# A change to a kernel

A Trainium2 kernel in Tile. Each change is traced through the code before it is run; then its result is given, and at the end why.

## The inputs

From the reference program:

~~~python
D_MODEL = 2048
BATCH = 1
SEQ = 256
DEPTH = 1
GRID_W = 64
CTX_LEN = 256
N_MOD = 9
D_FF = 5504
A_HEADS = 8
A_HEAD_DIM = 128
A_DIM = A_HEADS * A_HEAD_DIM
A_CHUNK = 128
ROWS_PER_CHUNK = A_CHUNK // GRID_W
SSD_HEADS = 16
SSD_HEAD_DIM = 64
SSD_DIM = SSD_HEADS * SSD_HEAD_DIM
SSD_GROUPS = 2
SSD_HPG = SSD_HEADS // SSD_GROUPS
SSD_STATE = 128
SSD_CHUNK = 128
CONV_W = 5
XBC_DIM = SSD_DIM + 2 * SSD_GROUPS * SSD_STATE
MIX_DIM = A_DIM + SSD_DIM
IN_COLS = 2 * A_DIM + SSD_DIM + XBC_DIM + 2 * SSD_HEADS
EPS = 1e-6
kernel_name = 'hybrid_gmlp_ssd_macaron_prefix_block'
_first_inputs = setup_inputs
_narrow_inputs = setup_inputs
~~~

The reference program's inputs, by name, type and shape:

~~~text
x: float32 [1, 256, 2048]
c: float32 [1, 2048]
ctx: float32 [1, 256, 2048]
c_ctx: float32 [2048]
w_mod: float32 [1, 2048, 18432]
b_mod: float32 [1, 18432]
norm_ffn1: float32 [1, 2048]
ffn1_w_gate: float32 [1, 2048, 5504]
ffn1_w_up: float32 [1, 2048, 5504]
ffn1_w_down: float32 [1, 5504, 2048]
norm_mix: float32 [1, 2048]
w_in: float32 [1, 2048, 4640]
conv_w: float32 [1, 5, 1536]
conv_b: float32 [1, 1536]
dt_bias: float32 [1, 2, 16]
a_log: float32 [1, 2, 16]
d_skip: float32 [1, 16]
ssd_norm_g: float32 [1, 1024]
gmlp_norm_g: float32 [1, 1024]
gmlp_norm_b: float32 [1, 1024]
gmlp_w_s: float32 [1, 8, 128, 128]
gmlp_b_s: float32 [1, 8, 128]
w_out: float32 [1, 2048, 2048]
norm_ffn2: float32 [1, 2048]
ffn2_w_gate: float32 [1, 2048, 5504]
ffn2_w_up: float32 [1, 2048, 5504]
ffn2_w_down: float32 [1, 5504, 2048]
norm_final: float32 [2048]
~~~

## The kernel

This version passes the check below.

~~~python
from collections import deque
from contextlib import ExitStack
import concourse.bass as bass
import concourse.tile as tile
from concourse import mybir
from concourse.masks import make_identity
from concourse._compat import with_exitstack
F32 = mybir.dt.float32
F32R = mybir.dt.float32r
AF = mybir.ActivationFunctionType
ALU = mybir.AluOpType
PSUM = bass.MemoryType.PSUM
P = 128
D = 2048
KT = D // P
KP = KT // 2
DFF = 5504
FT = DFF // P
TX = 256
T = 512
A_DIM = 1024
SSD = 1024
NH = 16
EPS = 1e-6
O1 = 2048
O2 = 3072
O3 = 4608
NSLOT = 70
@with_exitstack
def tile_block(ctx: ExitStack, tc: tile.TileContext, a, out: bass.AP):
    nc = tc.nc
    cp = ctx.enter_context(tc.tile_pool(name="cp", bufs=1))
    sp = ctx.enter_context(tc.tile_pool(name="sp", bufs=NSLOT))
    rp = ctx.enter_context(tc.tile_pool(name="rp", bufs=7))
    wp = ctx.enter_context(tc.tile_pool(name="wp", bufs=3))
    gp = ctx.enter_context(tc.tile_pool(name="gp", bufs=4, space=PSUM))
    dp = ctx.enter_context(tc.tile_pool(name="dp", bufs=2, space=PSUM))
    mp = ctx.enter_context(tc.tile_pool(name="mp", bufs=2, space=PSUM))
    count = [0]
    def uid(s):
        count[0] += 1
        return f"{s}_{count[0]}"
    def slot(shape, dt=F32, n="s"):
        return sp.tile(shape, dt, tag="slot", name=uid(n))
    def const(shape, n, dt=F32):
        return cp.tile(shape, dt, tag=n, name=n)
    def small(t, src):
        nc.gpsimd.dma_start(t, src)
    def raw(shape, src):
        t = rp.tile(shape, F32, tag="raw", name=uid("raw"))
        nc.sync.dma_start(t, src)
        return t
    def split(src, shape):
        hi = wp.tile(shape, F32R, tag="hi", name=uid("hi"))
        lo = wp.tile(shape, F32R, tag="lo", name=uid("lo"))
        nc.scalar.copy(hi, src)
        nc.vector.tensor_tensor(lo, src, hi.bitcast(F32), op=ALU.subtract)
        return hi, lo
    def loaded(shape, src):
        return lambda: split(raw(shape, src), shape)
    def loaded1(w, k0, nk, c0, n):
        def f():
            wr = raw([P, nk, n], krows(w, k0, nk, c0, n))
            res = []
            for i in range(nk):
                h, l = slot([P, n], F32R, n="wh"), slot([P, n], F32R, n="wl")
                nc.scalar.copy(h, wr[:, i, :])
                nc.vector.tensor_tensor(l, wr[:, i, :], h.bitcast(F32), op=ALU.subtract)
                res.append((h, l))
            return res
        return f
    def bank():
        return gp.tile([P, 512], F32, tag="gu", name=uid("gu"))
    def dbank():
        return dp.tile([P, 512], F32, tag="dn", name=uid("dn"))
    def mbank():
        return mp.tile([P, 512], F32, tag="mi", name=uid("mi"))
    def mm3(ps, w, x, first, last):
        wh, wl = w
        xh, xl = x
        nc.tensor.matmul(ps, lhsT=wh, rhs=xh, start=first, stop=False)
        nc.tensor.matmul(ps, lhsT=wh, rhs=xl, start=False, stop=False)
        nc.tensor.matmul(ps, lhsT=wl, rhs=xh, start=False, stop=last)
    def krows(w, k0, nk, c0, n):
        return w[k0 * P:(k0 + nk) * P, c0:c0 + n].rearrange("(k p) n -> p k n", p=P)
    tt = nc.vector.tensor_tensor
    stt = nc.vector.scalar_tensor_tensor
    ts = nc.vector.tensor_scalar
    act = nc.scalar.activation
    ptt = nc.gpsimd.tensor_tensor
    bias_bc = const([P, 32], "bias_bc")
    small(bias_bc, a["dt_bias"].rearrange("o d h -> o (d h)").partition_broadcast(P))
    alog_bc = const([P, 32], "alog_bc")
    small(alog_bc, a["a_log"].rearrange("o d h -> o (d h)").partition_broadcast(P))
    dsk = const([P, NH], "dsk")
    small(dsk, a["d_skip"].partition_broadcast(P))
    cv = const([P, 2, KT], "cv")
    nc.sync.dma_start(cv[:, 0, :], a["c"].rearrange("b (p j) -> (b p) j", j=KT))
    nc.sync.dma_start(cv[:, 1, :], a["c_ctx"].rearrange("(p j) -> p j", j=KT))
    xin = {}
    for q in range(4):
        for i in range(4):
            t = slot([P, 512], n="xin")
            src = (a["x"] if i < 2 else a["ctx"])[0]
            nc.sync.dma_start(t, src[(i % 2) * P:(i % 2 + 1) * P, q * 512:(q + 1) * 512])
            xin[i, q] = t
    v1 = slot([P, P], n="v1")
    v2 = slot([P, P], n="v2")
    v3 = slot([P, P], n="v3")
    off = {}
    n1 = 0
    for n, k in (("norm_ffn1", 16), ("norm_mix", 16), ("norm_ffn2", 16), ("conv_b", 12)):
        nc.sync.dma_start(v1[n1:n1 + k, :], a[n].rearrange("o (r q) -> (o r) q", q=P))
        off[n] = n1
        n1 += k
    nc.sync.dma_start(v1[n1:n1 + 8, :], a["gmlp_b_s"].rearrange("o h q -> (o h) q"))
    off["gmlp_b_s"] = n1
    n1 += 8
    nc.sync.dma_start(v2[0:60, :], a["conv_w"].rearrange("o w (r q) -> (o w r) q", q=P))
    bm = a["b_mod"].rearrange("o (r q) -> (o r) q", q=P)
    nc.sync.dma_start(v2[60:76, :], bm[128:144, :])
    nc.sync.dma_start(v3, bm[0:128, :])
    ident = const([P, P], "ident")
    make_identity(nc, ident)
    ones = const([P, P], "ones")
    nc.gpsimd.memset(ones, 1.0)
    sc = const([P, KT, 32], "sc")
    nc.gpsimd.memset(sc, 0.0)
    act(sc[:, :, 0:2].rearrange("p j v -> p v j"), cv, AF.Silu)
    def mask(n, step, mult, op):
        m = const([P, P], n)
        nc.gpsimd.affine_select(
            out=m, in_=ones, compare_op=op, fill=0.0, base=0,
            pattern=[[step, P]], channel_multiplier=mult,
        )
        return m
    LE = mask("LE", 1, -1, ALU.is_ge)
    LT = mask("LT", 1, -1, ALU.is_gt)
    GE = mask("GE", -1, 1, ALU.is_ge)
    GT = mask("GT", -1, 1, ALU.is_gt)
    tasks = []
    side = deque()
    credit = [0.0]
    def add(load, mm, steps=0, budget=0.0):
        tasks.append([load, mm, [], steps, budget])
    def then(f):
        tasks[-1][2].append(f)
    def work(budget):
        credit[0] = min(credit[0], 3.0) + budget
        while side and credit[0] > 0:
            cost, f = side.popleft()
            credit[0] -= cost
            f()
    def staged(items, lag=1):
        for t in range(len(items) + lag * (max(len(i) for i in items) - 1)):
            for j in range(len(items)):
                if j <= t and (t - j) % lag == 0 and (t - j) // lag < len(items[j]):
                    side.append(items[j][(t - j) // lag])
    def run():
        ready = deque()
        n = 0
        for t in range(len(tasks)):
            while n < len(tasks) and n <= t + 2:
                ready.append(tasks[n][0] and tasks[n][0]())
                n += 1
            load, mm, after, steps, budget = tasks[t]
            mm(ready.popleft())
            for f in after:
                f()
            step(steps)
            work(budget)
    XT = [slot([P, 2, TX], n="xt") for _ in range(KP)]
    XC = [slot([P, 2, TX], n="xc") for _ in range(KP)]
    def xpair(kp, v):
        return (XT if v == 0 else XC)[kp]
    def xcol(k, v):
        return xpair(k // 2, v)[:, k % 2, :]
    def rstd(r, src, n):
        ts(r, src, 1.0 / n, EPS, op0=ALU.mult, op1=ALU.add)
        act(r, r, AF.Sqrt)
        nc.vector.reciprocal(r, r)
    def rstd_rows(sums, nt):
        st = {}
        def total():
            ps = mbank()
            for j, pieces in enumerate(sums()):
                for i, x in enumerate(pieces):
                    nc.tensor.matmul(ps[:, j:j + 1], lhsT=x, rhs=ones[:, 0:1], start=(i == 0), stop=(i == len(pieces) - 1))
            st["ps"] = ps
        def root():
            r = slot([P, nt], n="r")
            rstd(r, st["ps"][:, 0:nt], D)
            dg = st["dg"] = slot([P, nt, P], n="dg")
            tt(dg, ident.unsqueeze(1).broadcast_to([P, nt, P]), r.unsqueeze(2).broadcast_to([P, nt, P]), op=ALU.mult)
        def spread():
            ps = mbank()
            nc.tensor.matmul(ps[:, 0:nt * P], lhsT=ones, rhs=st["dg"], start=True, stop=True)
            R = st["R"] = slot([P, nt * P], n="R")
            nc.scalar.copy(R, ps[:, 0:nt * P])
        return st, [(0.0, total), (1.0, root), (0.0, spread)]
    acc = []
    for kp in range(KP):
        for v in range(2):
            ps = bank()
            for k in range(2):
                for i in range(2):
                    kx = 2 * kp + k
                    nc.tensor.transpose(ps[:, k * TX + i * P:k * TX + (i + 1) * P],
                                        xin[2 * v + i, kx // 4][:, (kx % 4) * P:(kx % 4 + 1) * P], ident)
            x = xpair(kp, v)
            (nc.vector.tensor_copy if kp % 2 == 0 or v == 0 else nc.scalar.copy)(x, ps.rearrange("p (k t) -> p k t", k=2))
            sq = slot([P, 2, TX], n="sq")
            act(sq, x, AF.Square)
            if kp == 0:
                acc.append(sq)
            else:
                (ptt if v else tt)(acc[v], acc[v], sq, op=ALU.add)
    hh, hl = [], []
    def h_new():
        hh.clear()
        hl.clear()
        for _ in range(KT):
            hh.append(slot([P, T], F32R, n="hh"))
            hl.append(slot([P, T], F32R, n="hl"))
    def modulated(kp, vs, R, G, S, mul):
        st = {}
        a0, a1 = vs[0] * TX, (vs[-1] + 1) * TX
        def scale():
            for v in vs:
                st[v] = slot([P, 2, TX], n="xr")
                mul(st[v], xpair(kp, v), R(v).unsqueeze(1).broadcast_to([P, 2, TX]), op=ALU.mult)
        def affine():
            for i in range(2):
                k = 2 * kp + i
                t = st["t", i] = slot([P, a1 - a0], n="t")
                for v in vs:
                    act(t[:, v * TX - a0:(v + 1) * TX - a0], st[v][:, i, :], AF.Identity, scale=G(k, v), bias=S(k, v))
        def parts():
            for i in range(2):
                k = 2 * kp + i
                t, h = st["t", i], hh[k][:, a0:a1]
                nc.vector.tensor_copy(h, t)
                tt(hl[k][:, a0:a1], t, h.bitcast(F32), op=ALU.subtract)
        return [(0.0, scale), (0.1, affine), (1.06 * len(vs), parts)]
    vt = const([P, n1 + 76 + P], "vt")
    def small_turn():
        vps = mbank()
        nc.tensor.transpose(vps[:, 0:n1], v1[0:n1, :], ident[0:n1, 0:n1])
        nc.tensor.transpose(vps[:, 128:204], v2[0:76, :], ident[0:76, 0:76])
        nc.tensor.transpose(vps[:, 256:384], v3, ident)
        nc.vector.tensor_copy(vt[:, 0:n1], vps[:, 0:n1])
        nc.vector.tensor_copy(vt[:, n1:n1 + 76], vps[:, 128:204])
        nc.vector.tensor_copy(vt[:, n1 + 76:], vps[:, 256:384])
    def vec(n, j, k=1):
        return vt[:, off[n] + j:off[n] + j + k]
    def convw(w, j):
        return vt[:, n1 + w * 12 + j:n1 + w * 12 + j + 1]
    def bmod(part, t, n):
        s = part * KT + t
        s = n1 + 76 + s if s < 128 else n1 + 60 + s - 128
        return vt[:, s:s + n]
    wmod = a["w_mod"][0].rearrange("(p j) n -> p j n", j=KT)
    MOD = [const([P, KT, 2 if p_ < 5 else 1], f"mod{p_}") for p_ in range(9)]
    def mod_load(part, tp, j0):
        n0 = part * D + tp * 256
        return wmod[:, j0:j0 + 4, n0:n0 + 256]
    def gemv(ps, w, j0):
        for i in range(4):
            nc.tensor.matmul(
                ps[32 * i:32 * i + 32, :], lhsT=sc[:, j0 + i, :], rhs=w(i),
                start=(j0 == 0), stop=(j0 == KT - 4),
            )
    def mod_take(ps, parts):
        st = {}
        def copy():
            st["m"] = slot([P, 512], n="m")
            nc.vector.tensor_copy(st["m"], ps)
        def turn():
            pt = mbank()
            for i in range(4):
                nc.tensor.transpose(pt[:, i * P:(i + 1) * P], st["m"][:, i * P:(i + 1) * P], ident)
            for i, (part, tp) in enumerate(parts):
                dst = MOD[part][:, 2 * tp:2 * tp + 2, :]
                nc.vector.tensor_reduce(
                    out=dst,
                    in_=pt[:, i * 256:(i + 1) * 256].rearrange("p (t g w) -> p t w g", g=4, w=32)[:, :, 0:2, :],
                    axis=mybir.AxisListType.X, op=ALU.add,
                )
                tt(dst, dst, bmod(part, 2 * tp, 2).unsqueeze(2).broadcast_to([P, 2, 2]), op=ALU.add)
        return copy, turn
    def scale_of(part, n, k0=0, k1=KT):
        m = MOD[part][:, k0:k1, :]
        stt(m, m, 1.0, vec(n, k0, k1 - k0).unsqueeze(2).broadcast_to([P, k1 - k0, m.shape[2]]),
            op0=ALU.add, op1=ALU.mult)
    def column(part):
        return lambda k, v: MOD[part][:, k, v:v + 1]
    def background():
        todo = [((p_, tp), (p_, tp + 1)) for p_ in (2, 3, 4) for tp in range(0, KP, 2)]
        late = deque()
        for parts in todo:
            ps = mbank()
            for i, (p_, tp) in enumerate(parts):
                for j0 in range(0, KT, 4):
                    w = raw([P, 4, 256], mod_load(p_, tp, j0))
                    gemv(ps[:, i * 256:(i + 1) * 256], lambda x: w[:, x, :], j0)
                    if late:
                        late.popleft()()
                    yield
            copy, turn = mod_take(ps, parts)
            copy()
            late.append(turn)
            if parts[0] == (2, KP - 2):
                late.popleft()()
                ts(MOD[2], MOD[2], 0.5, None, op0=ALU.mult)
        late.popleft()()
        scale_of(4, "norm_mix")
        for p_ in (6, 7, 5, 8):
            for q in range(4):
                acc = slot([P, 512], n="macc")
                n0 = p_ * D + q * 512
                for j0 in range(0, KT, 2):
                    w = raw([P, 2, 512], wmod[:, j0:j0 + 2, n0:n0 + 512])
                    for i in range(2):
                        s = sc[:, j0 + i, 0:1]
                        if j0 + i == 0:
                            ts(acc, w[:, 0, :], s, None, op0=ALU.mult)
                        else:
                            stt(acc, w[:, i, :], s, acc, op0=ALU.mult, op1=ALU.add)
                    if late:
                        late.popleft()()
                    yield
                def total(p_=p_, q=q, acc=acc):
                    ps = mbank()
                    for i in range(4):
                        nc.tensor.matmul(ps[:, i:i + 1], lhsT=acc[:, i * P:(i + 1) * P], rhs=ones[:, 0:1],
                                         start=True, stop=True)
                    tt(MOD[p_][:, 4 * q:4 * q + 4, 0], ps[:, 0:4], bmod(p_, 4 * q, 4), op=ALU.add)
                late.append(total)
        late.popleft()()
        ts(MOD[8], MOD[8], 0.5, None, op0=ALU.mult)
        scale_of(7, "norm_ffn2")
    bg = background()
    def step(n=1):
        for _ in range(n):
            next(bg, None)
    wg, wu, wd = (a["ffn1_w_" + n][0] for n in ("gate", "up", "down"))
    h_new()
    N0 = 3
    def first_mods(kp):
        ps = mbank()
        for i, part in enumerate((1, 0)):
            for j0 in range(0, KT, 4):
                w = raw([P, 4, 256], mod_load(part, kp, j0))
                gemv(ps[:, i * 256:(i + 1) * 256], lambda x: w[:, x, :], j0)
        return mod_take(ps, ((1, kp), (0, kp)))
    take = first_mods(0)
    R0, pieces = rstd_rows(lambda: [[acc[j // 2][:, i, (j % 2) * P:(j % 2 + 1) * P] for i in range(2)] for j in range(4)], 4)
    def first_h(kp, take):
        scale, affine, parts = modulated(
            kp, (0, 1), lambda v: R0["R"][:, v * TX:(v + 1) * TX], column(1), column(0), ptt)
        take[0]()
        scale[1]()
        take[1]()
        scale_of(1, "norm_ffn1", 2 * kp, 2 * kp + 2)
        affine[1]()
        parts[1]()
    pieces[0][1]()
    small_turn()
    for cost, f in pieces[1:]:
        f()
    first_h(0, take)
    first_h(1, first_mods(1))
    g0 = []
    def first_cols(kp, n, w):
        def mm(hl_):
            hi, lo = hl_
            if not g0:
                g0.extend([bank() for _ in range(4)] + [dbank() for _ in range(2)])
            for i in range(2):
                k = 2 * kp + i
                for t in range(N0):
                    c = slice(t * P, (t + 1) * P)
                    mm3(g0[n * N0 + t], (hi[:, i, c], lo[:, i, c]), (hh[k], hl[k]), k == 0, k == KT - 1)
        add(loaded([P, 2, N0 * P], krows(w, 2 * kp, 2, 0, N0 * P)), mm)
    def gated(dst, g, u):
        s = slot([P, T], n="sg")
        act(s, g, AF.Silu)
        tt(s, s, u, op=ALU.mult)
        h = slot([P, T], F32R, n="ah")
        l = slot([P, T], F32R, n="al")
        nc.scalar.copy(h, s)
        tt(l, s, h.bitcast(F32), op=ALU.subtract)
        dst.append((h, l))
    for kp in range(KP):
        for n, w in enumerate((wg, wu)):
            first_cols(kp, n, w)
        if kp + 2 < KP:
            then(lambda kp=kp: first_h(kp + 2, first_mods(kp + 2)))
    def pair(m, dst, steps):
        ps = {}
        def unit(n, w, k0):
            def mm(hl_):
                hi, lo = hl_
                if k0 == 0:
                    ps[n] = [bank(), bank()]
                for i in range(4):
                    k = k0 + i
                    for t in range(2):
                        c = slice(t * P, (t + 1) * P)
                        mm3(ps[n][t], (hi[:, i, c], lo[:, i, c]), (hh[k], hl[k]), k == 0, k == KT - 1)
            add(loaded([P, 4, 256], krows(w, k0, 4, m * P, 256)), mm, steps)
        for n, w in enumerate((wg, wu)):
            for k0 in range(0, KT, 4):
                unit(n, w, k0)
        for t in range(2):
            then(lambda t=t: gated(dst, ps[0][t], ps[1][t]))
    def down(m0, n, act_t, vs, after=lambda dg: None, steps=1, budget=0.0):
        a0, a1 = vs[0] * TX, (vs[-1] + 1) * TX
        def fold(d, ps):
            for v in vs:
                x = xcol(d, v)
                stt(x, ps[:, v * TX:(v + 1) * TX], MOD[2][:, d, v:v + 1], x, op0=ALU.mult, op1=ALU.add)
        def unit(dg, st, f0, fn):
            def mm(hl_):
                hi, lo = hl_
                if f0 == 0:
                    st.extend([(dbank if dg % 2 else bank)() for _ in range(2)])
                for dd in range(2):
                    c = slice(dd * P, (dd + 1) * P)
                    for i in range(fn):
                        f = f0 + i
                        h, l = act_t[f]
                        mm3(st[dd][:, a0:a1], (hi[:, i, c], lo[:, i, c]), (h[:, a0:a1], l[:, a0:a1]), f == 0, f == n - 1)
            add(loaded([P, fn, 256], krows(wd, m0 + f0, fn, dg * 256, 256)), mm, steps, budget)
        for dg in range(KP):
            st = []
            for f0 in range(0, n, 4):
                unit(dg, st, f0, min(4, n - f0))
            for dd in range(2):
                then(lambda dg=dg, dd=dd, st=st: fold(2 * dg + dd, st[dd]))
            then(lambda dg=dg: after(dg))
    def mixer_norm(v):
        st = {}
        def squares(kp):
            sq = slot([P, 2, TX], n="sq")
            act(sq, xpair(kp, v), AF.Square)
            if kp == 0:
                st["acc"] = sq
            else:
                tt(st["acc"], st["acc"], sq, op=ALU.add)
        def chain():
            R, pieces = rstd_rows(lambda: [[st["acc"][:, i, j * P:(j + 1) * P] for i in range(2)] for j in range(2)], 2)
            side.extend(pieces)
            staged([modulated(kp, (v,), lambda _: R["R"], column(4), column(3), ptt) for kp in range(KP)])
        return squares, chain
    m = 0
    chunks = [7, 6, 6, 6, 6, 6, 6]
    for ci, n in enumerate(chunks):
        m0 = m
        act_t = []
        if m == 0:
            for t in range(N0):
                then(lambda t=t, dst=act_t: gated(dst, g0[t], g0[N0 + t]))
            m = N0
        while m < m0 + n:
            pair(m, act_t, 2 if ci == 0 else 1)
            m += 2
        if ci < len(chunks) - 1:
            down(m0, n, act_t, (0, 1))
    then(lambda: [None for _ in bg])
    for v in range(2):
        squares, chain = mixer_norm(v)
        down(m0, n, act_t, (v,), squares, 0, 0.7)
        if v == 0:
            then(h_new)
        then(lambda: work(1000))
        then(chain)
    win = a["w_in"][0]
    def tok_block(w, r0, c0, n, lh, ll, ks, pss, new, budget=1.3, lag=0):
        late = deque()
        nk = len(ks)
        def mms(idx, hi, lo, c):
            cs = slice(c * P, (c + 1) * P)
            k = ks[idx]
            mm3(pss[c][:, 0:n], (lh(k)[:, cs], ll(k)[:, cs]), (hi, lo), idx == 0, idx == nk - 1)
        def flush(cnt):
            while late and cnt:
                mms(*late.popleft())
                cnt -= 1
        def unit(u, un):
            def mm(hl_):
                if u == 0:
                    pss.extend([new() for _ in range(2)])
                if not lag:
                    hi, lo = hl_
                    hl_ = [(hi[:, i, :], lo[:, i, :]) for i in range(un)]
                for i in range(un):
                    mms(u + i, *hl_[i], 0)
                    late.append((u + i, *hl_[i], 1))
                    if len(late) > lag:
                        flush(1)
            add(loaded1(w, r0 + ks[u], un, c0, n) if lag else loaded([P, un, n], krows(w, r0 + ks[u], un, c0, n)),
                mm, 0, budget)
        for u in range(0, nk, 2):
            unit(u, min(2, nk - u))
        return flush
    KS = list(range(KT))
    hk = (lambda k: hh[k]), (lambda k: hl[k])
    def proj(c0, func, n, dst):
        pss = []
        tok_block(win, 0, c0, 512, hk[0], hk[1], KS, pss, bank)
        def take(c):
            t = slot([P, 512], n=n)
            act(t, pss[c], func)
            dst.append(t)
        for c in range(2):
            then(lambda c=c: take(c))
    zs = {0: [], 1: []}
    proj(O1, AF.Silu, "zs", zs[0])
    then(lambda: work(1000))
    pbc = []
    def bc_unit(k):
        def mm(hl_):
            hi, lo = hl_
            if k == 0:
                pbc.extend([bank()[:, 0:w] for w in (T, T, TX, TX)] + [dbank()[0:32, :]])
            for t, (ps, w) in enumerate(zip(pbc, (T, T, TX, TX, T))):
                c = slice(t * P, t * P + ps.shape[0])
                mm3(ps, (hi[:, c], lo[:, c]), (hh[k][:, 0:w], hl[k][:, 0:w]), k == 0, k == KT - 1)
        add(loaded([P, 544], win[k * P:(k + 1) * P, O2 + 8 * P:O3 + 32]), mm, 0, 1.9)
    for k in range(KT):
        bc_unit(k)
    sgb = []
    DT = const([P, 4, 32], "DT")
    AA = const([P, 4, 32], "AA")
    EX = const([P, 4, 96], "EX")
    DTE = const([P, 4, 32], "DTE")
    def dt_chain():
        st = {}
        def take():
            st["dts"] = slot([32, T], n="dts")
            nc.vector.tensor_copy(st["dts"], pbc[4])
            act(alog_bc, alog_bc, AF.Exp)
        def turn():
            pt = mbank()
            for i in range(4):
                nc.tensor.transpose(pt[:, i * 32:(i + 1) * 32], st["dts"][:, i * P:(i + 1) * P], ident[0:32, 0:32])
            xb = st["xb"] = slot([P, 4, 32], n="xb")
            tt(xb, pt[:, 0:P].rearrange("p (i h) -> p i h", h=32), bias_bc.unsqueeze(1).broadcast_to([P, 4, 32]), op=ALU.add)
            ee = st["ee"] = slot([P, 4, 32], n="ee")
            act(ee, xb, AF.Abs)
            act(ee, ee, AF.Exp, scale=-1.0)
        def plus():
            xb, ee = st["xb"], st["ee"]
            uu = slot([P, 4, 32], n="uu")
            ts(uu, ee, 1.0, None, op0=ALU.add)
            act(DT, uu, AF.Ln)
            cr = slot([P, 4, 32], n="cr")
            ts(cr, uu, -1.0, None, op0=ALU.add)
            tt(cr, ee, cr, op=ALU.subtract)
            nc.vector.reciprocal(uu, uu)
            tt(cr, cr, uu, op=ALU.mult)
            ts(xb, xb, 0.0, None, op0=ALU.max)
            tt(cr, cr, xb, op=ALU.add)
            tt(DT, DT, cr, op=ALU.add)
            stt(AA, DT, -1.0, alog_bc.unsqueeze(1).broadcast_to([P, 4, 32]), op0=ALU.mult, op1=ALU.mult)
        def sums():
            pe = mbank().rearrange("p (i c) -> p i c", i=4)
            for i in range(4):
                af, ab = AA[:, i, 0:16], AA[:, i, 16:32]
                for o, m_, r_ in ((0, GT, af), (16, LT, ab), (64, LE, af), (80, GE, ab)):
                    nc.tensor.matmul(pe[:, i, o:o + 16], lhsT=m_, rhs=r_, start=True, stop=True)
                nc.tensor.matmul(pe[:, i, 32:64], lhsT=ones, rhs=AA[:, i, :], start=True, stop=True)
            act(EX, pe[:, :, 0:96], AF.Exp)
            tt(DTE, DT, EX[:, :, 0:32], op=ALU.mult)
        return [(0.6, take), (0.4, turn), (2.4, plus), (0.2, sums)]
    def hb(v, n=8, w=64):
        return v.unsqueeze(2).broadcast_to([P, n, w])
    def dec(s, c, d, g):
        o = 32 + d * 16 + g * 8
        return hb(EX[:, s * 2 + c, o:o + 8])
    xtm = {}
    for g in range(2):
        for s in range(2):
            for c in range(2):
                xtm[s, c, g] = slot([P, 512], n="xtm")
    btm = [slot([P, 2, 256], n="btm") for _ in range(2)]
    BT = slot([P, 2, TX], n="BT")
    CT = slot([P, 2, TX], n="CT")
    def conv(j, pss, n):
        ns = 1 if j >= 10 else 2
        x, y = slot([P, ns, TX], n="cx"), slot([P, ns, TX], n="cy")
        def take():
            nc.scalar.copy(x, pss[n].rearrange("p (s t) -> p s t", s=ns))
            act(y, x, AF.Identity, scale=convw(2, j), bias=vec("conv_b", j))
        def taps():
            for q in (0, 1, 3, 4):
                o = q - 2
                d0, d1 = max(0, -o), TX - max(0, o)
                stt(y[:, :, d0:d1], x[:, :, d0 + o:d1 + o], convw(q, j), y[:, :, d0:d1], op0=ALU.mult, op1=ALU.add)
            if j >= 10:
                act(CT[:, j - 10, :], y[:, 0, :], AF.Silu)
                return
            if j >= 8:
                act(BT[:, j - 8, :], y[:, 0, :], AF.Silu)
            act(y, y, AF.Silu)
        def turn():
            pt = mbank()
            for i in range(4):
                nc.tensor.transpose(pt[:, i * P:(i + 1) * P], y[:, i // 2, (i % 2) * P:(i % 2 + 1) * P], ident)
            for i in range(4):
                s, c = i // 2, i % 2
                if j >= 8:
                    dst = btm[s][:, c, (j - 8) * P:(j - 7) * P]
                else:
                    dst = xtm[s, c, j // 4][:, (j % 4) * P:(j % 4 + 1) * P]
                (nc.vector.tensor_copy if i % 2 else nc.scalar.copy)(dst, pt[:, i * P:(i + 1) * P])
        return [(0.0, take), (2.4 if ns == 2 else 1.3, taps)] + ([(0.5, turn)] if j < 10 else [])
    def bc_side():
        c = [conv(8 + i, pbc, i) for i in range(4)]
        d = dt_chain()
        staged([c[2], c[3], c[0], c[1], d])
    then(bc_side)
    def x_block(j0, budget):
        pss = []
        def unit(k0):
            def mm(hl_):
                hi, lo = hl_
                if k0 == 0:
                    pss.extend([bank() for _ in range(4)])
                for i in range(2):
                    k = k0 + i
                    for t in range(4):
                        c = slice(t * P, (t + 1) * P)
                        mm3(pss[t], (hi[:, i, c], lo[:, i, c]), (hh[k], hl[k]), k == 0, k == KT - 1)
            add(loaded([P, 2, 512], krows(win, k0, 2, O2 + j0 * P, 512)), mm, 0, budget)
        for k0 in range(0, KT, 2):
            unit(k0)
        then(lambda: staged([conv(j0 + i, pss, i) for i in range(4)]))
    def h3(t):
        return t.rearrange("p (h e) -> p h e", h=8)
    prev = {}
    def states(d, g):
        c1, c2 = (0, 1) if d == 0 else (1, 0)
        xw, ps = {}, {}
        def weigh(s, c):
            def f():
                xw[s, c] = slot([P, 512], n="xw")
                ptt(h3(xw[s, c]), h3(xtm[s, c, g]),
                    hb(DTE[:, s * 2 + c, d * 16 + g * 8:d * 16 + g * 8 + 8]), op=ALU.mult)
            return f
        def mm(s, c):
            ps[s, c] = dbank()
            nc.tensor.matmul(ps[s, c], lhsT=btm[s][:, c, g * P:(g + 1) * P], rhs=xw[s, c], start=True, stop=True)
        def s1():
            mm(1, c1)
            h = prev[c1, d, g] = slot([P, 512], n="h")
            tt(h3(h), h3(ps[1, c1]), dec(1, c2, d, g), op=ALU.mult)
        def s2():
            mm(1, c2)
            h = prev[c1, d, g]
            tt(h, h, ps[1, c2], op=ALU.add)
        def s3():
            mm(0, c1)
            q = prev[c2, d, g] = slot([P, 512], n="q")
            tt(h3(q), h3(prev[c1, d, g]), dec(0, c1, d, g), op=ALU.mult)
            tt(q, q, ps[0, c1], op=ALU.add)
        return [[(0.2, weigh(1, c1)), (0.7, s1)], [(0.2, weigh(1, c2)), (0.7, s2)], [(0.2, weigh(0, c1)), (1.3, s3)]]
    cbt = {}
    def cbs():
        cb = mbank().rearrange("p (i q) -> p i q", i=4)
        for c in range(2):
            for g in range(2):
                cs = slice(c * P, (c + 1) * P)
                nc.tensor.matmul(cb[:, c * 2 + g, :], lhsT=BT[:, g, cs], rhs=CT[:, g, cs], start=True, stop=True)
        for n, m_ in (("U", LE), ("L", GE)):
            cbt[n] = slot([P, 4, P], n="cb")
            tt(cbt[n], cb, m_.unsqueeze(1).broadcast_to([P, 4, P]), op=ALU.mult)
    ys = {}
    mix = {}
    def heads(c, g):
        st = {}
        def ramps(hq):
            def f():
                h0 = g * 8 + hq * 4
                rf, rb = slot([P, 4, P], n="rf"), slot([P, 4, P], n="rb")
                tt(rf, LE.unsqueeze(1).broadcast_to([P, 4, P]), hb(AA[:, c, h0:h0 + 4], 4, P), op=ALU.mult)
                ptt(rb, GE.unsqueeze(1).broadcast_to([P, 4, P]), hb(AA[:, c, 16 + h0:20 + h0], 4, P), op=ALU.mult)
                st["r", hq] = rf, rb
            return f
        def decays(hq):
            def f():
                h0 = g * 8 + hq * 4
                rf, rb = st["r", hq]
                sg = mbank()
                nc.tensor.matmul(sg, lhsT=GT, rhs=rf, start=True, stop=False)
                nc.tensor.matmul(sg, lhsT=LT, rhs=rb, start=False, stop=True)
                es, w3 = slot([P, 4, P], n="es"), slot([P, 4, P], n="w3")
                act(es, sg.rearrange("p (h q) -> p h q", h=4), AF.Exp)
                for h in range(4):
                    ts(w3[:, h, :], cbt["U"][:, c * 2 + g, :], DT[:, c, h0 + h:h0 + h + 1], None, op0=ALU.mult)
                    stt(w3[:, h, :], cbt["L"][:, c * 2 + g, :], DT[:, c, 16 + h0 + h:17 + h0 + h], w3[:, h, :],
                        op0=ALU.mult, op1=ALU.add)
                st["w", hq] = es, w3
            return f
        def diag(hq):
            def f():
                es, w3 = st["w", hq]
                tt(w3, w3, es, op=ALU.mult)
                if hq == 0:
                    st["y"] = dbank()
                for h in range(4):
                    e = (hq * 4 + h) * 64
                    nc.tensor.matmul(st["y"][:, e:e + 64], lhsT=w3[:, h, :], rhs=xtm[0, c, g][:, e:e + 64],
                                     start=True, stop=True)
            return f
        def skip():
            y = ys[c, g] = slot([P, 512], n="y")
            ptt(h3(y), h3(xtm[0, c, g]), hb(dsk[:, g * 8:g * 8 + 8]), op=ALU.mult)
        def add():
            tt(ys[c, g], ys[c, g], st["y"], op=ALU.add)
        def off(d):
            def f():
                y = ys[c, g]
                cs = slice(c * P, (c + 1) * P)
                po = mbank()
                nc.tensor.matmul(po, lhsT=CT[:, g, cs], rhs=prev[c, d, g], start=True, stop=True)
                t2 = slot([P, 512], n="t2")
                o = 64 + d * 16 + g * 8
                tt(h3(t2), h3(po), hb(EX[:, c, o:o + 8]), op=ALU.mult)
                ptt(y, y, t2, op=ALU.add)
            return f
        def norm():
            y = ys[c, g]
            ptt(y, y, zs[g][c], op=ALU.mult)
            jk = slot([P, 512], n="jk")
            st["ss"] = slot([P, 1], n="ss")
            act(jk, y, AF.Square, accum_out=st["ss"])
        def norm2():
            rstd(st["ss"], st["ss"], 512)
            stt(ys[c, g], ys[c, g], st["ss"], sgb[g], op0=ALU.mult, op1=ALU.mult)
        return [[(0.6, ramps(0)), (1.4, decays(0)), (0.7, diag(0))],
                [(0.6, ramps(1)), (1.4, decays(1)), (0.7, diag(1)), (0.6, add)],
                [(0.1, skip), (0.1, lambda: None), (0.7, off(0)), (0.7, off(1))]], [(0.1, norm), (0.8, norm2)]
    def to_feat(key, srcs):
        items = []
        for i in range(0, 4, 2):
            def f(i=i):
                pt = mbank()
                for k in range(2):
                    for c in range(2):
                        nc.tensor.transpose(pt[:, k * TX + c * P:k * TX + (c + 1) * P],
                                            srcs()[c][:, (i + k) * P:(i + k + 1) * P], ident)
                p3 = pt.rearrange("p (k t) -> p k t", k=2)
                h = slot([P, 2, TX], F32R, n="mixh")
                l = slot([P, 2, TX], F32R, n="mixl")
                nc.scalar.copy(h, p3)
                tt(l, p3, h.bitcast(F32), op=ALU.subtract)
                mix[key * 2 + i // 2] = h, l
            items.append((0.7, f))
        return items
    def group_gain(g):
        sgb.append(slot([P, 512], n="sgbc"))
        small(sgb[g], a["ssd_norm_g"][:, g * 512:(g + 1) * 512].partition_broadcast(P))
    def ssd(g):
        side.append((0.0, lambda: group_gain(g)))
        staged([i for d in range(2) for i in states(d, g)])
        n0, n1_ = heads(0, g), heads(1, g)
        staged(n0[0] + n1_[0])
        staged([n0[1], n1_[1]])
        side.extend(to_feat(2 + g, lambda: [ys[0, g], ys[1, g]]))
    v_ = {0: [], 1: []}
    u_ = {0: [], 1: []}
    wsT = []
    def gate_weights(q):
        st = {}
        def load():
            st["w"] = slot([P, 4, P], n="wsr")
            small(st["w"], a["gmlp_w_s"][0, q * 4:q * 4 + 4].rearrange("h q k -> q h k"))
        def turn():
            pt = mbank()
            for i in range(4):
                nc.tensor.transpose(pt[:, i * P:(i + 1) * P], st["w"][:, i, :], ident)
            wsT.append(slot([P, 4, P], n="wsT"))
            nc.scalar.copy(wsT[q], pt.rearrange("p (i q) -> p i q", i=4))
        return [(1.0, load), (0.0, turn)]
    def v_norm(c):
        mv, rs = slot([P, 2], n="mv"), slot([P, 1], n="rs")
        def stats():
            st = slot([P, 2, 6], n="st")
            for q in range(2):
                nc.vector.bn_stats(st[:, q, :], v_[q][c])
            nc.vector.bn_aggr(mv, st.rearrange("p a b -> p (a b)"))
            rstd(rs, mv[:, 1:2], 1)
        def centre():
            for q in range(2):
                ts(v_[q][c], v_[q][c], mv[:, 0:1], rs, op0=ALU.subtract, op1=ALU.mult)
        return [(1.5, stats), (0.7, centre)]
    def v_affine(q):
        ws = {}
        def load():
            for n in ("gmlp_norm_g", "gmlp_norm_b"):
                ws[n] = slot([P, 512], n="gbc")
                small(ws[n], a[n][:, q * 512:(q + 1) * 512].partition_broadcast(P))
        def f():
            for n, op in (("gmlp_norm_g", ALU.mult), ("gmlp_norm_b", ALU.add)):
                for c in range(2):
                    ptt(v_[q][c], v_[q][c], ws[n], op=op)
        return [(0.5, load), (0.3, f)]
    def gate_heads(q, c):
        st = {}
        def mm():
            st["ps"] = mbank()
            for i in range(4):
                nc.tensor.matmul(st["ps"][:, i * P:(i + 1) * P], lhsT=wsT[q][:, i, :],
                                 rhs=v_[q][c][:, i * P:(i + 1) * P], start=True, stop=True)
        def gate():
            for i in range(4):
                x = u_[q][c][:, i * P:(i + 1) * P]
                stt(x, st["ps"][:, i * P:(i + 1) * P], vec("gmlp_b_s", q * 4 + i), x, op0=ALU.add, op1=ALU.mult)
        return [(0.0, mm), (1.0, gate)]
    def gmlp_side():
        staged([v_norm(c) for c in range(2)])
        staged([gate_weights(q) for q in range(2)])
        staged([v_affine(q) for q in range(2)])
    def u_side(q):
        staged([gate_heads(q, c) for c in range(2)])
        side.extend(to_feat(q, lambda: u_[q]))
    x_block(0, 4.0)
    then(lambda: side.append((1.3, cbs)))
    then(lambda: ssd(0))
    for q in range(2):
        proj(A_DIM + q * 512, AF.Gelu, "v", v_[q])
    x_block(4, 4.0)
    then(gmlp_side)
    proj(O1 + 512, AF.Silu, "zs", zs[1])
    then(lambda: ssd(1))
    for q in range(2):
        proj(q * 512, AF.Gelu, "u", u_[q])
        then(lambda q=q: u_side(q))
    Y = {}
    def residual(q, i):
        def f():
            pt = mbank()
            for k in range(4):
                nc.tensor.transpose(pt[:, k * P:(k + 1) * P], xcol(q * 4 + k, 0)[:, i * P:(i + 1) * P], ident)
            Y[i, q] = slot([P, 512], n="Y")
            nc.scalar.copy(Y[i, q], pt)
        return f
    grows = {}
    def gate_row(part, q):
        dg = slot([P, 4, P], n="dg")
        ptt(dg, ident.unsqueeze(1).broadcast_to([P, 4, P]),
            MOD[part][:, 4 * q:4 * q + 4, :].broadcast_to([P, 4, P]), op=ALU.mult)
        ps = mbank()
        nc.tensor.matmul(ps, lhsT=ones, rhs=dg, start=True, stop=True)
        grows[part, q] = slot([P, 512], n="grow")
        nc.scalar.copy(grows[part, q], ps)
    def rows(part, q):
        side.append((0.1, lambda: gate_row(part, q)))
    def residuals():
        for q in range(4):
            rows(5, q)
            side.extend([(0.1, residual(q, i)) for i in range(2)])
    then(residuals)
    ssq = [const([P, 4], f"ssq{i}") for i in range(2)]
    pick = lambda ts_: (lambda k: ts_[k // 2][:, k % 2, :])
    mixed = (lambda k: mix[k // 2][0][:, k % 2, :]), (lambda k: mix[k // 2][1][:, k % 2, :])
    order = [8, 9, 10, 11, 12, 13, 14, 15, 0, 1, 2, 3, 4, 5, 6, 7]
    def row_rstd(i):
        sr = slot([P, 1], n="sr")
        nc.vector.tensor_reduce(out=sr, in_=ssq[i], axis=mybir.AxisListType.X, op=ALU.add)
        rstd(sr, sr, D)
        return sr
    h2 = [[], []]
    def ffn2_norm(i):
        st = {}
        cs = slice(i * P, (i + 1) * P)
        def start():
            if not h2[0]:
                for x, n in zip(h2, ("hh", "hl")):
                    x.extend(slot([P, 2, TX], F32R, n=n) for _ in range(KP))
            sr = row_rstd(i)
            for q in range(4):
                st[q] = slot([P, 512], n="xr")
                ts(st[q], Y[i, q], sr, None, op0=ALU.mult)
        def turn(q):
            pt = mbank()
            for k in range(4):
                nc.tensor.transpose(pt[:, k * P:(k + 1) * P], st[q][:, k * P:(k + 1) * P], ident)
            t = st["t", q] = slot([P, 4, P], n="t")
            for k in range(4):
                kx = q * 4 + k
                act(t[:, k, :], pt[:, k * P:(k + 1) * P], AF.Identity, scale=MOD[7][:, kx, :], bias=MOD[6][:, kx, :])
        def parts(q):
            t = st["t", q]
            for k in range(0, 4, 2):
                kk = q * 2 + k // 2
                h = h2[0][kk][:, :, cs]
                nc.vector.tensor_copy(h, t[:, k:k + 2, :])
                tt(h2[1][kk][:, :, cs], t[:, k:k + 2, :], h.bitcast(F32), op=ALU.subtract)
        return start, turn, parts
    def mixed_out(pss, q, i):
        t = slot([P, 512], n="t5")
        tt(t, pss[i], grows[5, q], op=ALU.mult)
        tt(Y[i, q], Y[i, q], t, op=ALU.add)
        jk = slot([P, 512], n="jk")
        act(jk, Y[i, q], AF.Square, accum_out=ssq[i][:, q:q + 1])
    N2 = [ffn2_norm(i) for i in range(2)]
    for q in range(4):
        pss = []
        flush = tok_block(a["w_out"][0], 0, q * 512, 512, *mixed, order, pss, bank, 4.0 if q < 2 else 1.3, 8 if q == 3 else 0)
        if q < 3:
            for i in range(2):
                then(lambda pss=pss, q=q, i=i: mixed_out(pss, q, i))
    def seq(*fs):
        for f, *args in fs:
            then(lambda f=f, args=args: f(*args))
    seq((work, 1000), (mixed_out, pss, 3, 0), (N2[0][0],))
    add(None, lambda _: flush(4))
    seq((N2[0][1], 0))
    add(None, lambda _: flush(8))
    seq((N2[0][1], 1), (N2[0][2], 0), (mixed_out, pss, 3, 1), (N2[0][1], 2), (N2[0][2], 1), (N2[1][0],),
        (N2[0][1], 3), (N2[0][2], 2), (N2[1][1], 0), (N2[0][2], 3))
    wg, wu, wd = (a["ffn2_w_" + n][0] for n in ("gate", "up", "down"))
    h2p = (lambda k: h2[0][k // 2][:, k % 2, :]), (lambda k: h2[1][k // 2][:, k % 2, :])
    F = {}
    acts = []
    nf = []
    blocks = [512] * 10 + [384]
    def gain_rows():
        for q in range(4):
            rows(8, q)
            nf.append(slot([P, 512], n="nf"))
            small(nf[q], a["norm_final"][q * 512:(q + 1) * 512].unsqueeze(0).partition_broadcast(P))
    def silu(pg, srcs, n):
        for c in range(2):
            s = slot([P, 512], n="sg")
            act(s[:, 0:n], pg[c][:, 0:n], AF.Silu)
            srcs.append(s)
    def gate_up(pu, srcs, n):
        for c in range(2):
            s = srcs[c][:, 0:n]
            tt(s, s, pu[c][:, 0:n], op=ALU.mult)
    def transposed(srcs, n):
        for t0 in range(0, n // P, 2):
            tn = min(2, n // P - t0)
            pt = mbank()
            for k in range(tn):
                for c in range(2):
                    nc.tensor.transpose(pt[:, k * TX + c * P:k * TX + (c + 1) * P],
                                        srcs[c][:, (t0 + k) * P:(t0 + k + 1) * P], ident)
            p3 = pt.rearrange("p (k t) -> p k t", k=2)[:, 0:tn, :]
            h = slot([P, 2, TX], F32R, n="ah")
            l = slot([P, 2, TX], F32R, n="al")
            nc.scalar.copy(h[:, 0:tn, :], p3)
            tt(l[:, 0:tn, :], p3, h[:, 0:tn, :].bitcast(F32), op=ALU.subtract)
            acts.extend((h[:, k, :], l[:, k, :]) for k in range(tn))
    def accumulate(pss, q, first):
        for i in range(2):
            if first:
                F[i, q] = slot([P, 512], n="F")
                nc.scalar.copy(F[i, q], pss[i])
            else:
                tt(F[i, q], F[i, q], pss[i], op=ALU.add)
    def down2(m0, n):
        for q in range(4):
            pss = []
            tok_block(wd, m0, q * 512, 512, lambda k: acts[m0 + k][0], lambda k: acts[m0 + k][1],
                      list(range(n)), pss, dbank if q % 2 else bank)
            then(lambda pss=pss, q=q: accumulate(pss, q, m0 == 0))
    srcs = None
    done = 0
    for b, n in enumerate(blocks):
        pg, pu = [], []
        fl = tok_block(wg, 0, b * 512, n, *h2p, KS, pg, bank, lag=8 if b == 0 else 0)
        if b == 0:
            t0 = len(tasks) - 8
            for j, fs in enumerate([[(N2[1][1], 1), (N2[1][2], 0)], [(N2[1][1], 2), (N2[1][2], 1)],
                                    [(N2[1][1], 3), (N2[1][2], 2)], [(N2[1][2], 3)]]):
                for f, *args in fs:
                    tasks[t0 + j][2].append(lambda f=f, args=args: f(*args))
            add(None, lambda _, fl=fl: fl(16))
        else:
            tasks[len(tasks) - 5][2].append(lambda srcs=srcs, n=blocks[b - 1]: transposed(srcs, n))
        srcs = []
        then(lambda pg=pg, srcs=srcs, n=n: silu(pg, srcs, n))
        if b == 1:
            then(gain_rows)
        if b % 2 == 0 and 0 < b < 10:
            down2(done, 8)
            done += 8
        tok_block(wu, 0, b * 512, n, *h2p, KS, pu, bank)
        then(lambda pu=pu, srcs=srcs, n=n: gate_up(pu, srcs, n))
    down2(done, 8)
    tasks[len(tasks) - 14][2].append(lambda: transposed(srcs, 384))
    done += 8
    ws = {}
    psl = {}
    def prepare(q):
        for i in range(2):
            ptt(F[i, q], F[i, q], grows[8, q], op=ALU.mult)
            ptt(Y[i, q], Y[i, q], F[i, q], op=ALU.add)
    def last_mm(q, i, k):
        cs = slice(i * P, (i + 1) * P)
        if k == 0:
            psl[q, i] = (dbank if q % 2 else bank)()
        h, l = acts[done + k]
        mm3(psl[q, i], (h[:, cs], l[:, cs]), ws[q, k], k == 0, k == 2)
    def last_out(q, i):
        y = Y[i, q]
        tt(F[i, q], psl[q, i], grows[8, q], op=ALU.mult)
        tt(y, y, F[i, q], op=ALU.add)
        jk = slot([P, 512], n="jk")
        act(jk, y, AF.Square, accum_out=ssq[i][:, q:q + 1])
        (tt if q == 3 else ptt)(y, y, nf[q], op=ALU.mult)
    def finish(i):
        sr = row_rstd(i)
        for q in range(4):
            o = slot([P, 512], n="o")
            if q % 2 == 0:
                ts(o, Y[i, q], sr, None, op0=ALU.mult)
            else:
                act(o, Y[i, q], AF.Identity, scale=sr)
            (nc.sync if q % 2 else nc.scalar).dma_start(out[0, i * P:(i + 1) * P, q * 512:(q + 1) * 512], o)
    for q in range(4):
        for k0, nk in ((0, 2), (2, 1)):
            def mm(hl_, q=q, k0=k0):
                for x, p in enumerate(hl_):
                    ws[q, k0 + x] = p
                    last_mm(q, 0, k0 + x)
            add(loaded1(wd, done + k0, nk, q * 512, 512), mm)
            if k0 == 0:
                then(lambda q=q: prepare(q))
        then(lambda q=q: last_out(q, 0))
    for q in range(4):
        add(None, lambda _, q=q: [last_mm(q, 1, k) for k in range(3)])
        then(lambda q=q: last_out(q, 1))
        if q == 0:
            then(lambda: finish(0))
    then(lambda: finish(1))
    run()
_INS = [
    "x", "c", "ctx", "c_ctx", "w_mod", "b_mod", "norm_ffn1", "ffn1_w_gate", "ffn1_w_up", "ffn1_w_down",
    "norm_mix", "w_in", "conv_w", "conv_b", "dt_bias", "a_log", "d_skip", "ssd_norm_g", "gmlp_norm_g",
    "gmlp_norm_b", "gmlp_w_s", "gmlp_b_s", "w_out", "norm_ffn2", "ffn2_w_gate", "ffn2_w_up", "ffn2_w_down",
    "norm_final",
]
def kernel(**inputs):
    import numpy as _np
    import concourse.bacc as _bacc
    import concourse.tile as _tile
    from concourse import mybir as _mybir
    from concourse.bass_utils import run_bass_kernel_spmd as _run
    nc = _bacc.Bacc("TRN2", target_bir_lowering=False, num_devices=1)
    arrays, args = {}, {}
    for name in _INS:
        v = _np.ascontiguousarray(inputs[name])
        arrays[f"in_{name}_dram"] = v
        args[name] = nc.dram_tensor(f"in_{name}_dram", v.shape, _mybir.dt.from_np(v.dtype), kind="ExternalInput").ap()
    out = nc.dram_tensor("out_0_dram", (1, TX, D), F32, kind="ExternalOutput").ap()
    with _tile.TileContext(nc) as tc:
        tile_block(tc, args, out)
    r = _run(nc, [arrays], core_ids=[0])
    return r.results[0]["out_0_dram"]
~~~

## The check

Each version is built for the chip and then run in the instruction-level simulator with its race detector on. The run must end, and the outputs must be finite and agree with the reference within bounds. A version can fail by a data race, a semaphore race, a deadlock, NaN or inf, wrong values, a read of memory that it has not written, or a refusal by the build. The simulator fills memory that was never written with NaN and refuses most reads of bytes that still belong to an earlier tile. Tile gives a tile its slot at its first write; tiles of one tag take their slots in the order in which the code first writes them, while other ready work may be reordered; a deadlock over slots is found when the kernel is built.

## Change 1, to the kernel above

~~~diff
--- before.py
+++ after.py
@@ -264,12 +264,14 @@
     def mod_load(part, tp, j0):
         n0 = part * D + tp * 256
         return wmod[:, j0:j0 + 4, n0:n0 + 256]
-    def gemv(ps, w, j0):
+    def gemv(ps, w, j0, pin=None):
         for i in range(4):
-            nc.tensor.matmul(
+            mm = nc.tensor.matmul(
                 ps[32 * i:32 * i + 32, :], lhsT=sc[:, j0 + i, :], rhs=w(i),
                 start=(j0 == 0), stop=(j0 == KT - 4),
             )
+            if pin:
+                pin(mm)
     def mod_take(ps, parts):
         st = {}
         def copy():
@@ -346,14 +348,14 @@
     wg, wu, wd = (a["ffn1_w_" + n][0] for n in ("gate", "up", "down"))
     h_new()
     N0 = 3
-    def first_mods(kp):
+    def first_mods(kp, pin=None):
         ps = mbank()
         for i, part in enumerate((1, 0)):
             for j0 in range(0, KT, 4):
                 w = raw([P, 4, 256], mod_load(part, kp, j0))
-                gemv(ps[:, i * 256:(i + 1) * 256], lambda x: w[:, x, :], j0)
+                gemv(ps[:, i * 256:(i + 1) * 256], lambda x: w[:, x, :], j0, pin)
         return mod_take(ps, ((1, kp), (0, kp)))
-    take = first_mods(0)
+    take = first_mods(0, tc.keep_in_program_order)
     R0, pieces = rstd_rows(lambda: [[acc[j // 2][:, i, (j % 2) * P:(j % 2 + 1) * P] for i in range(2)] for j in range(4)], 4)
     def first_h(kp, take):
         scale, affine, parts = modulated(
@@ -1059,7 +1061,7 @@
         arrays[f"in_{name}_dram"] = v
         args[name] = nc.dram_tensor(f"in_{name}_dram", v.shape, _mybir.dt.from_np(v.dtype), kind="ExternalInput").ap()
     out = nc.dram_tensor("out_0_dram", (1, TX, D), F32, kind="ExternalOutput").ap()
-    with _tile.TileContext(nc) as tc:
+    with _tile.TileContext(nc, schedule_with_timeline_sim=True) as tc:
         tile_block(tc, args, out)
     r = _run(nc, [arrays], core_ids=[0])
     return r.results[0]["out_0_dram"]
~~~

### Trace

1. The diff, hunk by hunk.
- `gemv` gains `pin=None`, keeps the return of `nc.tensor.matmul` as `mm` and calls `pin(mm)` if given. Operands, shapes and flags are unaltered.
- `first_mods` gains `pin=None` and hands it to `gemv`. It touches one `mi` bank and eight `raw` tiles.
- `take = first_mods(0, tc.keep_in_program_order)`: only the first of the eight calls pins its matmuls.
- `TileContext(nc, schedule_with_timeline_sim=True)`: the order in which ready instructions are issued may change over the whole kernel.

2. Python level. Does the local name `mm` in `gemv` hide a needed name? `gemv` uses no other `mm`, and the outer `add(load, mm, ...)` parameters live in other functions. The background call `gemv(ps[:, i * 256:(i + 1) * 256], lambda x: w[:, x, :], j0)` gives no pin, so `if pin:` is false there. `first_h(1, first_mods(1))` and `first_mods(kp + 2)` also take the default. The signatures close.

3. New builder names. `keep_in_program_order` and `schedule_with_timeline_sim` are defined in lines that are left out, and the Trainium skill does not say what they do. The call shape is one instruction per call. From its name the method keeps the given instructions in their traced order, and the keyword selects how ready work is ordered. Nothing printed shows a refusal.

4. How many instructions are pinned? `for i, part in enumerate((1, 0))` with `j0` in 0, 4, 8, 12 gives eight `gemv` calls of four matmuls each, 32 in all. First trip: i=0, j0=0, `ps[0:32, 0:256]` to `ps[96:128, 0:256]`, start true. Middle: i=1, j0=0, columns 256 to 511 of the same bank, start true. Last: i=1, j0=12, stop true.

5. Why would the order matter? The PSUM page of the Trainium skill says a first matmul clears the written bits of the whole 2 KiB bank in the quadrants it writes. `ps` is `[P, 512]` in F32, so both halves share one bank. If i=1, j0=0 ran before i=0, j0=12, the earlier half would lose its partial sum. The two halves have disjoint columns. For call 0 the pin keeps all 32 in order, which puts i=0 wholly before i=1. That group is safe.

6. Is the same hazard open in `first_mods(1)` to `first_mods(7)` and in `background`, which are unpinned? Their matmuls read `w = raw([P, 4, 256], ...)`. All `raw` loads go out by `nc.sync.dma_start`, and tiles of tag `raw` are first written in code order, with seven slots. In call 1 the fifth gemv needs a tile loaded after those of the first four. The loads are each 128 x 4 x 256 x 4 bytes = 512 KiB, with equal shapes, so the fifth tile arrives after the fourth except under disordered completion. When several are ready together the choice goes by priority, and the earlier traced one comes first. A swap would need a later matmul to be ready while an earlier one is not.

7. What else is needed by those matmuls? `sc`, written once by `act(sc[:, :, 0:2]...)`, and the bank `ps`. Both are common to the two halves, so they do not make a later half ready first. In call 0 `sc` can be late, and several raw tiles then wait at once; that is the place where the operands of many matmuls can be there together, and it is the pinned one. The background's first trip takes `(2, 0)` then `(2, 1)` with the same loads in order; a middle trip for part 3 and the last for part 4 are alike.

8. Other banks with several accumulation groups. `total` in `rstd_rows` runs j=0 to 3, with two matmuls each, start at i=0. For j=0, 1 the operand is `acc[0]`; for j=2, 3 it is `acc[1]`. Could j=2 begin before j=0 and be cut? `acc[0]` is summed by `tt` and `acc[1]` by `ptt`; the skill puts a two-input GPSIMD add at about half the Vector engine's rate, so `acc[0]` tends to be ready first. Both operands of one j become ready together, so a pair would ordinarily issue together.

9. `sums`, `cbs`, `gate_heads`, `diag` and `total` in `background` use `start=True, stop=True` for each output, so clearing bits harms nobody. In `decays` the two matmuls write the same bytes, so the overlap orders them. `mm3` chains of `tok_block`, `pair` and `down` each use a bank of their own and are chained by overlap.

10. Deadlock by the pin? The pinned matmuls need the bank (the first `mi` tile), `sc` and raw tiles 1 to 8. Raw tile 8 needs a slot freed by the first gemv, which precedes it in the pinned order. No pinned matmul depends on anything traced after it, so an order edge backwards in the trace cannot close a cycle.

11. `mi` has two banks: call 0's `ps`, `total`'s `ps`, then `small_turn`'s `vps`. The third waits for `root`'s `rstd` read of `total`, or for `take[0]()`. `take[0]` copies `ps` on the Vector engine and needs only the pinned matmuls and a `slot`; `root` needs only `total`. Both are traced after `small_turn`, so they must pass its copies. Ready work may be reordered, and the copies to `vt` are not ready before the transposes. The pin orders no Vector instruction, so this stays open to progress.

12. `slot` pressure: 16 `xin`, three `v`, 16 `xt`/`xc`, and `sq` tiles released in turn. First-write order is unchanged by the diff, and at most 51 tiles precede `take[0]`'s `m`, below 70. Space is untouched, as no pool or shape changes.

13. Races: all waits are made by Tile from the order chosen, so another schedule gets its own semaphores. No raw increment or wait is written in the kernel.

14. Weighing. The arithmetic is the same, and the pin keeps call 0's matmuls in order. The access weighed most is a second-half start matmul in `first_mods`, which clears the first half's bits; for call 0 `pin(mm)` keeps it behind the first half's matmuls. A pass is the forecast; the leading danger is wrong values in an unpinned gemv under the new schedule, followed by a slot deadlock.

Verdict before the run: it passes the check (chance of passing: 69 in 100).

### Result

The version passed the check.

## Why change 1 passed

A near version deadlocked:

~~~text
DeadlockException: Deadlock detected!
Tile mi_110_404 (needed by I-405, InstMatmult from kernel.py::248) is waiting for a slot of tag 'mi' of pool 'mp' (bufs=2); all of that tag's slots are held by mi_100_346, mi_109_395.
If the tiles on a line above must be live at the same time, raise bufs= for their tag or give some of them another tag.
  line 1062, in kernel: with _tile.TileContext(nc, linearize=True) as tc:
~~~

From that version to this one:

~~~diff
--- before.py
+++ after.py
@@ -265,10 +265,12 @@
         n0 = part * D + tp * 256
         return wmod[:, j0:j0 + 4, n0:n0 + 256]
-    def gemv(ps, w, j0):
+    def gemv(ps, w, j0, pin=None):
         for i in range(4):
-            nc.tensor.matmul(
+            mm = nc.tensor.matmul(
                 ps[32 * i:32 * i + 32, :], lhsT=sc[:, j0 + i, :], rhs=w(i),
                 start=(j0 == 0), stop=(j0 == KT - 4),
             )
+            if pin:
+                pin(mm)
     def mod_take(ps, parts):
         st = {}
@@ -347,12 +349,12 @@
     h_new()
     N0 = 3
-    def first_mods(kp):
+    def first_mods(kp, pin=None):
         ps = mbank()
         for i, part in enumerate((1, 0)):
             for j0 in range(0, KT, 4):
                 w = raw([P, 4, 256], mod_load(part, kp, j0))
-                gemv(ps[:, i * 256:(i + 1) * 256], lambda x: w[:, x, :], j0)
+                gemv(ps[:, i * 256:(i + 1) * 256], lambda x: w[:, x, :], j0, pin)
         return mod_take(ps, ((1, kp), (0, kp)))
-    take = first_mods(0)
+    take = first_mods(0, tc.keep_in_program_order)
     R0, pieces = rstd_rows(lambda: [[acc[j // 2][:, i, (j % 2) * P:(j % 2 + 1) * P] for i in range(2)] for j in range(4)], 4)
     def first_h(kp, take):
@@ -1060,5 +1062,5 @@
         args[name] = nc.dram_tensor(f"in_{name}_dram", v.shape, _mybir.dt.from_np(v.dtype), kind="ExternalInput").ap()
     out = nc.dram_tensor("out_0_dram", (1, TX, D), F32, kind="ExternalOutput").ap()
-    with _tile.TileContext(nc, linearize=True) as tc:
+    with _tile.TileContext(nc, schedule_with_timeline_sim=True) as tc:
         tile_block(tc, args, out)
     r = _run(nc, [arrays], core_ids=[0])
~~~

The tightest place is tag `mi`, with `bufs=2`, around `small_turn()`. In code order `first_mods(0)` takes one bank, `total` the second and `small_turn` asks for a third. The first bank is read out by `take[0]()` and the second by `root`'s `rstd(r, st["ps"][:, 0:nt], D)`, and both are written after `small_turn()`.

The near version's `linearize=True` left neither reader a way ahead. Its message fits the code's name counter: 19 `xin` and `v` tiles, 16 `xt`/`xc`, 32 `gu`/`sq` and 32 `hh`/`hl` make 99. So `mi_100` is the first gemv bank; eight `raw` tiles follow; `mi_109` is `total`'s and `mi_110` is `vps`. I-405 is then likely `small_turn`'s first transpose.

In this version that keyword is replaced by `schedule_with_timeline_sim=True`, and only the matmuls of `first_mods(0, tc.keep_in_program_order)` are pinned. All of them come before the third request, and no Vector instruction is pinned. So `root`'s read may run before the transposes and free a bank. `take[0]`'s copy may not: its `m` is first written after `R` in tag `slot`, and `R` is copied from `spread`'s `mi` tile, which is first written after `vps`. The starting kernel has the same three requests and was protected by the same freedom. The rule comes from the message and the statement under The check that ready work may be reordered while tiles of one tag are first written in code order. By that order only `root`'s read can free the bank for `vps`.

On a chip. No chip run of this version is shown, and a pass in the simulator leaves that open.

The trace in hindsight. Step 11 decided it: it found the two banks, the third request and the two readers written later. It is false where it lets the third request be freed by `take[0]()`, which it says "needs only the pinned matmuls and a `slot`": the first-write order of tag `slot` puts `m` after `R`, and `R` needs an `mi` tile that comes after `vps`. Only `root`'s read could free the bank.

Step 12 is false: "at most 51 tiles precede `take[0]`'s `m`". 16 `xin`, 3 `v`, 16 `xt`/`xc` and 16 `sq` make 51, but `r`, `dg` and `R` are also first written before `m`, giving 54, still below 70. Step 7 is false where it says `sc` is "written once": `nc.gpsimd.memset(sc, 0.0)` writes it before the `act`. Both writes are common to the two halves, so its conclusion is not changed.

Step 14 put the start-flag clearing first and the slot deadlock second; the near run shows the deadlock as the demonstrated danger. Step 3 rested on left-out builder lines, and steps 6 and 7 on a guess about priority and load arrival. The pass settles the doubts of steps 6, 8 and 11 for this build and schedule in the simulator; other schedules of this version were not run.

To carry over. When a change alters how strictly Tile keeps program order, walk each small tag in code order and check whether a request beyond `bufs` comes before the readers that free its slots; such code needs at least one of those readers free to move ahead.
